# A change to a kernel

A Trainium2 kernel in Tile for eight cores. Each change is traced through the code before it is run; then its result is given, and at the end why.

## The inputs

From the reference program:

~~~python
D_MODEL = 1024
BATCH = 1
SEQ = 256
DEPTH = 2
N_Q_HEADS = 8
N_KV_HEADS = 2
HEAD_DIM = 128
Q_GROUP = N_Q_HEADS // N_KV_HEADS
ATTN_WIDTH = N_Q_HEADS * HEAD_DIM
KV_WIDTH = N_KV_HEADS * HEAD_DIM
ROPE_AXIS_DIM = HEAD_DIM // 2
ROPE_THETA = 10000.0
GRID_W = 64
Q_BLOCK = 128
LRU_WIDTH = D_MODEL
LRU_BLOCKS = 8
LRU_BLOCK_W = LRU_WIDTH // LRU_BLOCKS
CONV_WIDTH = 4
CONV_PAD_LEFT = 2
CONV_PAD_RIGHT = 1
LRU_C = 8.0
N_BRANCHES = 2
IN_WIDTH = ATTN_WIDTH + 2 * KV_WIDTH + 2 * LRU_WIDTH + N_BRANCHES * D_MODEL
D_FF = 2816
N_EXPERTS = 8
TOP_K = 2
EXPERT_FF = 3584
N_DENSE = (DEPTH + 1) // 2
N_MOE = DEPTH // 2
N_MOD = 6
NORM_EPS = 1e-6
kernel_name = "hybrid_rglru_gqa_axialrope_moe_encoder"
~~~

The reference program's inputs, by name, type and shape, before any split over the cores:

~~~text
x: bfloat16 [1, 256, 1024]
c: bfloat16 [1, 1024]
w_mod: bfloat16 [2, 1024, 6144]
b_mod: bfloat16 [2, 6144]
w_in: bfloat16 [2, 1024, 5632]
q_norm_gain: bfloat16 [2, 128]
k_norm_gain: bfloat16 [2, 128]
conv_w: bfloat16 [2, 4, 1024]
conv_b: bfloat16 [2, 1024]
lru_w_a: bfloat16 [2, 2, 8, 128, 128]
lru_b_a: bfloat16 [2, 2, 1024]
lru_w_x: bfloat16 [2, 2, 8, 128, 128]
lru_b_x: bfloat16 [2, 2, 1024]
lru_lambda: bfloat16 [2, 2, 1024]
w_o_attn: bfloat16 [2, 1024, 1024]
w_o_lru: bfloat16 [2, 1024, 1024]
w_out: bfloat16 [2, 1024, 1024]
ffn_w_gate: bfloat16 [1, 1024, 2816]
ffn_w_up: bfloat16 [1, 1024, 2816]
ffn_w_down: bfloat16 [1, 2816, 1024]
router_w: bfloat16 [1, 1024, 8]
router_b: bfloat16 [1, 8]
moe_w_gate: bfloat16 [1, 8, 1024, 3584]
moe_w_up: bfloat16 [1, 8, 1024, 3584]
moe_w_down: bfloat16 [1, 8, 3584, 1024]
final_gain: bfloat16 [1024]
~~~

## The kernel

This version passes the check below. Parts that the changes do not touch are left out, as marked.

~~~python
import math
import numpy as np
import ml_dtypes
import concourse.tile as tile
import concourse.bass as bass
from concourse import mybir
ALL = ("core_a", "core_b", "hbm")
BF = mybir.dt.bfloat16
F32 = mybir.dt.float32
ACT = mybir.ActivationFunctionType
OP = mybir.AluOpType
GROUPS = [list(range(8))]
EPS = 1e-6
P = 128
S = 256
def input_shard_spec():
    return {
        "w_mod": (None, None, ALL),
        "conv_w": (None, None, ALL),
        "conv_b": (None, ALL),
        "lru_w_a": (None, None, ALL, None, None),
        "lru_w_x": (None, None, ALL, None, None),
        "lru_b_a": (None, None, ALL),
        "lru_b_x": (None, None, ALL),
        "lru_lambda": (None, None, ALL),
        "w_o_attn": (None, None, ALL),
        "w_o_lru": (None, None, ALL),
        "w_out": (None, None, ALL),
# ... lines 29 to 37 stand in the diff
    inv = np.exp(-math.log(10000.0) * (2.0 * f / 64)).astype(np.float32)
    t = np.arange(256)
    ang = np.stack([(t // 64)[:, None] * inv, (t % 64)[:, None] * inv], axis=1)
    cos = np.stack([np.cos(ang)] * 2, axis=2).reshape(256, 128)
    sin = np.stack([-np.sin(ang), np.sin(ang)], axis=2).reshape(256, 128)
    cos = cos.reshape(2, 128, 128).transpose(1, 0, 2).reshape(128, 256)
    sin = sin.reshape(2, 128, 128).transpose(1, 0, 2).reshape(128, 256)
    ident = np.eye(128)
    ones = np.ones((128, 128))
    sel = np.zeros((128, 2, 32))
# ... lines 48 to 56 stand in the diff
    out = outs[0]
    V, A, G, T, SY = nc.vector, nc.scalar, nc.gpsimd, nc.tensor, nc.sync
    cb_np, cf_np = _consts()
    cbd = nc.inline_tensor(cb_np, name="cb_const")
    cfd = nc.inline_tensor(cf_np, name="cf_const")
    pid = nc.partition_id()
    from contextlib import ExitStack
# ... lines 64 to 98 stand in the diff
        rows2 = pb.tile([P, P], BF, name="rows2")
        xtok = pb.tile([P, 2, 1024], BF, name="hT", tag="hT", bufs=1)
        A.dma_start(out=cb[:], in_=cbd[:, :])
        A.dma_start(out=rows[0:8, :], in_=ins["c"].rearrange("o (k p) -> (o k) p", p=P))
        A.dma_start(out=rows[8:104, :], in_=ins["b_mod"].rearrange("l (k p) -> (l k) p", p=P))
        wmod = []
        for l in range(2):
            wm = pb.tile([P, 8, 768], BF, name=f"wmod{l}")
            wmod.append(wm)
        SY.dma_start(out=wmod[0][:, 0:4, :], in_=ins["w_mod"][0, 0:512].rearrange("(k p) f -> p k f", p=P))
        SY.dma_start(out=wmod[0][:, 4:8, :], in_=ins["w_mod"][0, 512:1024].rearrange("(k p) f -> p k f", p=P))
        A.dma_start(out=xtok[:], in_=ins["x"][0].rearrange("(t p) f -> p t f", p=P))
        A.dma_start(out=cf[:], in_=cfd[:, :])
        A.dma_start(out=rows2[0:8, :], in_=ins["conv_w"].rearrange("l j f -> (l j) f"))
        A.dma_start(out=rows2[8:10, :], in_=ins["conv_b"][:, :])
        A.dma_start(out=rows2[10:14, :], in_=ins["lru_b_a"].rearrange("l d f -> (l d) f"))
        A.dma_start(out=rows2[14:18, :], in_=ins["lru_b_x"].rearrange("l d f -> (l d) f"))
        A.dma_start(out=rows2[18:22, :], in_=ins["lru_lambda"].rearrange("l d f -> (l d) f"))
        grow = pb.tile([P, 2, 2, 128], BF, name="grow")
        A.dma_start(out=grow[:, 0], in_=ins["q_norm_gain"].rearrange("(o l) d -> o l d", o=1).broadcast_to([P, 2, 128]))
        A.dma_start(out=grow[:, 1], in_=ins["k_norm_gain"].rearrange("(o l) d -> o l d", o=1).broadcast_to([P, 2, 128]))
        def load_win(l):
            w = pb.tile([P, 8, 7, 128], BF, name="win", tag="win", bufs=1)
            kv = pid // 4
            for i, off in enumerate([pid * 128 + 1536, pid * 128, kv * 128 + 1024, kv * 128 + 1280,
                                     pid * 128 + 2560, pid * 128 + 3584, pid * 128 + 4608]):
                SY.dma_start(out=w[:, :, i, :], in_=ins["w_in"][l, :, bass.ds(off, 128)].rearrange("(k p) f -> p k f", p=P))
            return w
        def load_lru(l):
            w = pb.tile([P, 4, 128], BF, name="lruw", tag="lruw", bufs=2)
            SY.dma_start(out=w[:, 0:2, :], in_=ins["lru_w_a"][l, :, 0].rearrange("d i j -> i d j"))
            SY.dma_start(out=w[:, 2:4, :], in_=ins["lru_w_x"][l, :, 0].rearrange("d i j -> i d j"))
            return w
        def load_wo(l):
            w = pb.tile([P, 3, 8, 128], BF, name="wo", tag="wo", bufs=1)
            for i, n in enumerate(["w_o_attn", "w_o_lru", "w_out"]):
                SY.dma_start(out=w[:, i], in_=ins[n][l].rearrange("(k p) f -> p k f", p=P))
# ... lines 136 to 139 left out
        SY.dma_start(out=wmod[1][:, 0:4, :], in_=ins["w_mod"][1, 0:512].rearrange("(k p) f -> p k f", p=P))
        SY.dma_start(out=wmod[1][:, 4:8, :], in_=ins["w_mod"][1, 512:1024].rearrange("(k p) f -> p k f", p=P))
# ... lines 142 to 144 left out
        SY.dma_start(out=wfg[:], in_=ins["ffn_w_gate"][0].rearrange("(k p) f -> p k f", p=P))
        SY.dma_start(out=wfu[:], in_=ins["ffn_w_up"][0].rearrange("(k p) f -> p k f", p=P))
        SY.dma_start(out=wfd[:, 0:2, :], in_=ins["ffn_w_down"][0, 0:256].rearrange("(k p) f -> p k f", p=P))
        SY.dma_start(out=wfd[0:96, 2, :], in_=ins["ffn_w_down"][0, 256:352])
        pr = ps([P, 104], BF)
        T.transpose(pr[:], rows[0:104, :], ident[0:104, 0:104])
        vecs = pb.tile([P, 104], F32, name="vecs")
        V.tensor_copy(out=vecs[:], in_=pr[:])
        pr2 = ps([P, 22], BF)
        T.transpose(pr2[:], rows2[0:22, :], ident[0:22, 0:22])
        vec2 = pb.tile([P, 22], F32, name="vec2")
        V.tensor_copy(out=vec2[:], in_=pr2[:])
        cth = pb.tile([P, 8], F32, name="cth")
        A.activation(out=cth[:], in_=vecs[:, 0:8], func=ACT.Tanh, scale=0.5)
        cact2 = pb.tile([P, 8], F32, name="cact2")
        V.scalar_tensor_tensor(out=cact2[:], in0=cth[:], scalar=1.0, in1=vecs[:, 0:8], op0=OP.add, op1=OP.mult)
        cact = pb.tile([P, 8], BF, name="cact")
        V.tensor_scalar(out=cact[:], in0=cact2[:], scalar1=0.5, scalar2=None, op0=OP.mult)
        lam = vec2[:, 18:22]
        sp_a = pb.tile([P, 4], F32, name="sp_a")
        V.scalar_tensor_tensor(out=sp_a[:], in0=lam, scalar=-1.0, in1=lam, op0=OP.mult, op1=OP.min)
        sp_e = pb.tile([P, 4], F32, name="sp_e")
        A.activation(out=sp_e[:], in_=sp_a[:], func=ACT.Exp)
        sp_l = pb.tile([P, 4], F32, name="sp_l")
        A.activation(out=sp_l[:], in_=sp_e[:], func=ACT.Ln, bias=1.0)
        sp_m = pb.tile([P, 4], F32, name="sp_m")
        V.tensor_scalar(out=sp_m[:], in0=lam, scalar1=-1.0, scalar2=0.0, op0=OP.mult, op1=OP.max)
# ... lines 172 to 174 left out
        V.tensor_tensor(out=c4f, in0=sp_m[:], in1=sp_l[:], op=OP.add)
        V.tensor_scalar(out=c4f, in0=c4f, scalar1=4.0, scalar2=None, op0=OP.mult)
        V.tensor_scalar(out=c4n[:].rearrange("p l d -> p (l d)"), in0=c4f, scalar1=-1.0, scalar2=None, op0=OP.mult)
        c2 = pb.tile([P, 2, 2], F32, name="c2")
        c2b = pb.tile([P, 2, 2], F32, name="c2b")
        V.tensor_scalar(out=c2[:].rearrange("p l d -> p (l d)"), in0=c4f, scalar1=0.5, scalar2=None, op0=OP.mult)
        V.tensor_scalar(out=c2b[:].rearrange("p l d -> p (l d)"), in0=c4f, scalar1=0.5 * (1 + 1e-6), scalar2=None, op0=OP.mult)
        hb = pb.tile([P, 8], F32, name="hb")
        V.tensor_scalar(out=hb[:], in0=vec2[:, 10:18], scalar1=0.5, scalar2=None, op0=OP.mult)
        gcos = pb.tile([P, 2, 2, 2, 128], F32, name="gcos")
        gsin = pb.tile([P, 2, 2, 2, 128], F32, name="gsin")
        for l in range(2):
            for t in range(2):
                for i in range(2):
                    gr = grow[:, i, l, :]
                    G.tensor_tensor(out=gcos[:, l, t, i], in0=cosR[:, t * 128:(t + 1) * 128], in1=gr, op=OP.mult)
                    G.tensor_tensor(out=gsin[:, l, t, i].rearrange("p (a h f) -> p a h f", a=2, h=2),
# ... lines 192 to 194 left out
        for l in range(2):
            for j in range(4):
                G.tensor_scalar(out=diag[:, l, j], in0=ident, scalar1=vec2[:, 4 * l + j:4 * l + j + 1], scalar2=None, op0=OP.mult)
        def all_gather(dst, src, pattern="R p f -> S p R f"):
            with tc.collective(replica_groups=GROUPS, shared_outs=[dst], sems=1) as cc:
                (recv,) = cc.sems
                inc = cc.remote_dma_broadcast_einops(dst, src, remote_sem=recv, repeat=pattern)
                cc.wait_inc(recv, inc, acquire=[dst])
        def all_to_all(dst, src, pattern):
            with tc.collective(replica_groups=GROUPS, shared_outs=[dst], sems=1) as cc:
                (recv,) = cc.sems
                inc = cc.remote_dma_broadcast_einops(dst, src, remote_sem=recv, rearrange=pattern)
                cc.wait_inc(recv, inc, acquire=[dst])
        sc32, shT, gown = [], [], []
        def do_mod(l):
            pm = ps([P, 6])
            for j in range(6):
                for k in range(8):
                    T.matmul(pm[:, j:j + 1], wmod[l][:, k, j * 128:(j + 1) * 128], cact[:, k:k + 1], start=(k == 0), stop=(k == 7))
            mine = pb.tile([P, 6], F32, name=f"modmine{l}")
            V.tensor_copy(out=mine[:], in_=pm[:])
            raw = pb.tile([P, 8, 6], F32, name=f"modraw{l}")
            all_gather(raw[:], mine[:])
            m = modT[l]
            mf = m[:].rearrange("p a b -> p (a b)")
            V.tensor_tensor(out=mf, in0=raw[:].rearrange("p a b -> p (a b)"), in1=vecs[:, 8 + 48 * l:8 + 48 * (l + 1)], op=OP.add)
            s32 = pa.tile([P, 2, 8], F32, name=f"sc32_{l}")
            for i, ty in enumerate((1, 4)):
                V.tensor_scalar(out=s32[:, i, :], in0=mf[:, ty * 8:ty * 8 + 8], scalar1=1.0, scalar2=32.0, op0=OP.add, op1=OP.mult)
            sc32.append(s32)
            shT.append([mf[:, 0:8], mf[:, 24:32]])
            go = pa.tile([P, 6], F32, name=f"gown{l}")
            V.tensor_copy(out=go[:], in_=mf.rearrange("p (t k) -> p t k", k=8)[:, :, bass.ds(pid, 1)].rearrange("p t o -> p (t o)"))
            g1h = pa.tile([P, 1], F32, name=f"g1h{l}")
            V.tensor_scalar(out=g1h[:], in0=go[:, 2:3], scalar1=0.5, scalar2=None, op0=OP.mult)
            gown.append((g1h, go[:, 5:6]))
        do_mod(0)
        xT = pb.tile([P, 8, S], BF, name="xT", tag="xT", bufs=2)
        for k in range(8):
            pt = ps([P, S], BF)
            for t in range(2):
                T.transpose(pt[:, t * 128:(t + 1) * 128], xtok[:, t, k * 128:(k + 1) * 128], ident)
            if k % 2 == 0:
                V.tensor_copy(out=xT[:, k, :], in_=pt[:])
            else:
# ... lines 240 to 245 stand in the diff
            pcol = ps([P, 2])
            sq = pool.tile([P, 8, S], BF, name="sq", tag="mh", bufs=1)
            for k in range(8):
                if k % 2 == 0:
                    A.activation(out=sq[:, k], in_=x[:, k, :], func=ACT.Square)
                else:
                    V.tensor_tensor(out=sq[:, k], in0=x[:, k, :], in1=x[:, k, :], op=OP.mult)
            for t in range(2):
                for k in range(8):
                    T.matmul(pcol[:, t:t + 1], sq[:, k, t * 128:(t + 1) * 128], ones[:, 0:1], start=(k == 0), stop=(k == 7))
            rc = pool.tile([P, 2], F32, name="rc", tag="rc", bufs=2)
            V.tensor_scalar(out=rc[:], in0=pcol[:], scalar1=1024 * EPS, scalar2=None, op0=OP.add)
            rcol = pool.tile([P, 2], F32, name="rcol", tag="rcol", bufs=2)
            G.tensor_tensor(out=rcol[:], in0=rc[:], in1=mhalf, op=OP.pow)
            dg_ = pool.tile([P, 2, 128], F32, name="rdg", tag="rdg", bufs=1)
            for t in range(2):
                V.tensor_scalar(out=dg_[:, t], in0=identf, scalar1=rcol[:, t:t + 1], scalar2=None, op0=OP.mult)
            prow = ps([P, S])
            T.matmul(prow[:], onesf[:], dg_[:].rearrange("p t f -> p (t f)"), start=True, stop=True)
            rsb = pool.tile([P, S], F32, name="rsb", tag="rsb", bufs=2)
            V.tensor_copy(out=rsb[:], in_=prow[:])
            for k in range(8):
                t1 = pool.tile([P, S], F32, name="nt", tag="nt", bufs=2)
                V.scalar_tensor_tensor(out=t1[:], in0=x[:, k, :], scalar=sc32[l][:, which, k:k + 1], in1=rsb[:], op0=OP.mult, op1=OP.mult)
                A.activation(out=h[:, k, :], in_=t1[:], func=ACT.Identity, bias=shT[l][which][:, k:k + 1])
            return h, rsb
        share = {"h0": "T0", "h1": "T1", "g2": "t1_q", "g3": "t2_q",
                 "xg": "nt2", "m0": "gt0", "m1": "gt1"}
        def tmp(shape, dt, name, bufs=1):
            name = share.get(name, name)
            return pb.tile(shape, dt, name=name, tag=name, bufs=bufs)
        def mixer(l, x, win, wo):
            h, _ = norm_mod(pb, x, l, 0)
            def proj(i):
                p_ = ps([P, S])
                for k in range(8):
                    T.matmul(p_[:], win[:, k, i, :], h[:, k, :], start=(k == 0), stop=(k == 7))
                return p_
            pxr = proj(0)
            xrp = tmp([P, 260], BF, "xrp")
            G.memset(xrp[:, 0:2], 0.0)
            G.memset(xrp[:, 258:260], 0.0)
            V.tensor_copy(out=xrp[:, 2:258], in_=pxr[:])
            pc = ps([P, S])
            for j in range(4):
                T.matmul(pc[:], diag[:, l, j], xrp[:, j:j + 256], start=(j == 0), stop=(j == 3))
            xc = tmp([P, S], BF, "xc")
            V.tensor_scalar(out=xc[:], in0=pc[:], scalar1=vec2[:, 8 + l:9 + l], scalar2=None, op0=OP.add)
            vt = tmp([P, 2, 128], BF, "vt")
            qkr = tmp([P, 2, 2, 128], BF, "qkr")
            for t in range(2):
                pq = ps([P, 3, 128])
                for k in range(8):
                    T.matmul(pq[:].rearrange("p a f -> p (a f)"), h[:, k, t * 128:(t + 1) * 128],
                             win[:, k, 1:4, :].rearrange("p a f -> p (a f)"), start=(k == 0), stop=(k == 7))
                A.activation(out=vt[:, t], in_=pq[:, 2], func=ACT.Copy)
                s2 = tmp([P, 2], F32, "s2", 2)
                jk = tmp([P, 128], BF, "jk", 2)
                for i in range(2):
                    A.activation(out=jk[:], in_=pq[:, i], func=ACT.Square, accum_out=s2[:, i:i + 1])
                V.tensor_scalar(out=s2[:], in0=s2[:], scalar1=1.0 / 128, scalar2=EPS, op0=OP.mult, op1=OP.add)
                r2 = tmp([P, 2], F32, "r2", 2)
                G.tensor_tensor(out=r2[:], in0=s2[:], in1=mhalf, op=OP.pow)
                qn = tmp([P, 2, 128], F32, "qn", 2)
                for i in range(2):
                    V.tensor_scalar(out=qn[:, i], in0=pq[:, i], scalar1=r2[:, i:i + 1], scalar2=None, op0=OP.mult)
                t1 = tmp([P, 2, 128], F32, "t1_q")
                V.tensor_tensor(out=t1[:], in0=qn[:], in1=gcos[:, l, t], op=OP.mult)
                t2 = tmp([P, 2, 128], F32, "t2_q")
# ... lines 315 to 317 left out
                V.tensor_tensor(out=qkr[:, t], in0=t1[:], in1=t2[:], op=OP.add)
            qkT = tmp([P, 2, S], BF, "qkT")
            pqk = ps([P, 2, S], BF)
# ... lines 321 to 336 left out
            pt = tmp([P, 2, S], BF, "pT")
            ptp = [ps([P, S], BF) for _ in range(2)]
            for t in range(2):
                psc = ps([P, S])
                T.matmul(psc[:], qkT[:, 0, t * 128:(t + 1) * 128], qkT[:, 1], start=True, stop=True)
                mx = tmp([P, 1], F32, "mx", 2)
                V.reduce_max(out=mx[:], in_=psc[:], axis=mybir.AxisListType.X)
                nb = tmp([P, 1], F32, "nb", 2)
                V.tensor_scalar(out=nb[:], in0=mx[:], scalar1=-(128 ** -0.5), scalar2=None, op0=OP.mult)
                pe = tmp([P, S], BF, "pe", 2)
                sm = tmp([P, 1], F32, "sm", 2)
                A.activation(out=pe[:], in_=psc[:], func=ACT.Exp, scale=128 ** -0.5, bias=nb[:], accum_out=sm[:])
                rs_ = tmp([P, 1], F32, "rsm", 2)
                V.reciprocal(out=rs_[:], in_=sm[:])
                pn = tmp([P, S], BF, "pn", 2)
                V.tensor_scalar(out=pn[:], in0=pe[:], scalar1=rs_[:], scalar2=None, op0=OP.mult)
                for c in range(2):
                    T.transpose(ptp[c][:, t * 128:(t + 1) * 128], pn[:, c * 128:(c + 1) * 128], ident)
            for c in range(2):
                V.tensor_copy(out=pt[:, c], in_=ptp[c][:])
            po = ps([P, S])
            for c in range(2):
                T.matmul(po[:], vt[:, c], pt[:, c], start=(c == 0), stop=(c == 1))
            ot = tmp([P, S], BF, "ot")
            A.activation(out=ot[:], in_=po[:], func=ACT.Copy)
            ag_o = pb.tile([P, 8, S], BF, name="ag_o", tag="ag_o", bufs=1)
            all_gather(ag_o[:], ot[:])
            hs = []
            for d in range(2):
                a_ = tmp([P, S], F32, f"a{d}")
                A.activation(out=a_[:], in_=thr[d][:], func=ACT.Exp, scale=c4n[:, l, d:d + 1], bias=c4n[:, l, d:d + 1])
                Tt = tmp([P, S], F32, f"T{d}")
                A.activation(out=Tt[:], in_=thr[d][:], func=ACT.Tanh, scale=c2[:, l, d:d + 1], bias=c2b[:, l, d:d + 1])
                sT = tmp([P, S], F32, f"thr{d}")
                A.activation(out=sT[:], in_=Tt[:], func=ACT.Sqrt)
                v_ = thi[d]
                V.scalar_tensor_tensor(out=v_[:], in0=thi[d][:], scalar=1.0, in1=xc[:], op0=OP.add, op1=OP.mult)
                V.scalar_tensor_tensor(out=sT[:], in0=a_[:], scalar=1.0, in1=sT[:], op0=OP.add, op1=OP.mult)
                u_ = tmp([P, S], F32, f"u{d}")
                V.tensor_tensor(out=u_[:], in0=sT[:], in1=v_[:], op=OP.mult)
                h_ = tmp([P, S], F32, f"h{d}")
                if d == 0:
                    V.tensor_tensor_scan(out=h_[:], data0=a_[:], data1=u_[:], initial=0.0, op0=OP.mult, op1=OP.add)
                else:
                    V.tensor_tensor_scan(out=h_[:, ::-1], data0=a_[:, ::-1], data1=u_[:, ::-1], initial=0.0, op0=OP.mult, op1=OP.add)
                hs.append(h_)
            pg = proj(4)
            xg = tmp([P, S], F32, "xg")
            A.activation(out=xg[:], in_=pg[:], func=ACT.Copy)
            g2 = tmp([P, S], F32, "g2")
            A.activation(out=g2[:], in_=pg[:], func=ACT.Square, scale=math.sqrt(0.044715))
            g3 = tmp([P, S], F32, "g3")
            V.scalar_tensor_tensor(out=g3[:], in0=g2[:], scalar=1.0, in1=xg[:], op0=OP.add, op1=OP.mult)
            gth = tmp([P, S], F32, "gth")
            A.activation(out=gth[:], in_=g3[:], func=ACT.Tanh, scale=math.sqrt(2.0 / math.pi))
            gl = tmp([P, S], F32, "gl")
            V.scalar_tensor_tensor(out=gl[:], in0=gth[:], scalar=1.0, in1=xg[:], op0=OP.add, op1=OP.mult)
            hsum = tmp([P, S], F32, "hsum")
            G.tensor_tensor(out=hsum[:], in0=hs[0][:], in1=hs[1][:], op=OP.add)
            yl = tmp([P, S], BF, "yl")
            V.scalar_tensor_tensor(out=yl[:], in0=hsum[:], scalar=0.25, in1=gl[:], op0=OP.mult, op1=OP.mult)
            ag_l = pb.tile([P, 8, S], BF, name="ag_l", tag="ag_l", bufs=1)
            all_gather(ag_l[:], yl[:])
            gts = []
            for i in range(2):
                pg_ = proj(5 + i)
                t_ = tmp([P, S], F32, f"gt{i}")
                A.activation(out=t_[:], in_=pg_[:], func=ACT.Tanh, scale=0.5)
                gts.append(t_)
            ms = []
            for i, ag in enumerate((ag_o, ag_l)):
                py = ps([P, S])
                for k in range(8):
                    T.matmul(py[:], wo[:, i, k, :], ag[:, k, :], start=(k == 0), stop=(k == 7))
                m_ = gts[i]
                V.scalar_tensor_tensor(out=m_[:], in0=gts[i][:], scalar=1.0, in1=py[:], op0=OP.add, op1=OP.mult)
                ms.append(m_)
            mg = tmp([P, S], BF, "mg")
            V.tensor_tensor(out=mg[:], in0=ms[0][:], in1=ms[1][:], op=OP.add)
            ag_m = pb.tile([P, 8, S], BF, name="ag_o", tag="ag_o", bufs=1)
            all_gather(ag_m[:], mg[:])
# ... lines 418 to 438 stand in the diff
            w_ = 128 if j < 2 else 96
            pg = ps([P, S])
            pu = ps([P, S])
# ... lines 442 to 450 stand in the diff
        for o in range(8):
            pd = ps([P, S])
            for j in range(3):
                w_ = 128 if j < 2 else 96
                T.matmul(pd[:], wfd[0:w_, j, o * 128:(o + 1) * 128], hid[0:w_, j, :], start=(j == 0), stop=(j == 2))
            if o % 2 == 0:
                V.tensor_copy(out=part[:, o, :], in_=pd[:])
            else:
                A.activation(out=part[:, o, :], in_=pd[:], func=ACT.Copy)
        rcv = pb.tile([P, 8, S], BF, name="ag_l", tag="ag_l", bufs=1)
        all_to_all(rcv[:], part[:], "R p S f -> S p R f")
        psum = ps([P, S])
# ... lines 463 to 533 stand in the diff
        SY.dma_start(out=gain_bc[:], in_=ins["final_gain"].rearrange("(o f) -> o f", o=1).broadcast_to([32, 1024]))
        yr = pd_.tile([P, 2, 1024], BF, name="yr")
        all_to_all(yr[:], yp, "R (S b) t f -> S (R b) t f")
        xr_ = pd_.tile([32, 1024], F32, name="xr_")
        g2r = pd_.tile([32, 1024], F32, name="g2r")
        for hf in range(2):
            px = ps([32, 512], BF)
            pgx = ps([32, 512])
            for kk in range(4):
                k = hf * 4 + kk
                T.transpose(px[:, kk * 128:(kk + 1) * 128], xo[:, k, :], ident)
                dg = pd_.tile([P, P], F32, name="dg", tag="dg", bufs=2)
                V.tensor_scalar(out=dg[:], in0=identf, scalar1=modT[1][:].rearrange("p a b -> p (a b)")[:, 40 + k:41 + k], scalar2=None, op0=OP.mult)
                T.matmul(pgx[:, kk * 128:(kk + 1) * 128], onesf[:, 0:32], dg[:], start=True, stop=True)
            V.tensor_copy(out=xr_[:, hf * 512:(hf + 1) * 512], in_=px[:])
            V.tensor_copy(out=g2r[:, hf * 512:(hf + 1) * 512], in_=pgx[:])
        xf = pd_.tile([32, 1024], F32, name="xf")
        st = pd_.tile([32, 2], F32, name="st")
        junk = pd_.tile([32, 1024], F32, name="junk")
        for hf in range(2):
            pf = ps([32, 512])
            for t in range(2):
                T.matmul(pf[:], sel[:, t, :], yr[:, t, hf * 512:(hf + 1) * 512], start=(t == 0), stop=(t == 1))
            sl = slice(hf * 512, (hf + 1) * 512)
            V.tensor_tensor(out=xf[:, sl], in0=pf[:], in1=g2r[:, sl], op=OP.mult)
            V.tensor_tensor(out=xf[:, sl], in0=xf[:, sl], in1=xr_[:, sl], op=OP.add)
            A.activation(out=junk[:, sl], in_=xf[:, sl], func=ACT.Square, accum_out=st[:, hf:hf + 1])
        rf = pd_.tile([32, 1], F32, name="rf")
        V.tensor_tensor(out=rf[:], in0=st[:, 0:1], in1=st[:, 1:2], op=OP.add)
        V.tensor_scalar(out=rf[:], in0=rf[:], scalar1=1.0 / 1024, scalar2=EPS, op0=OP.mult, op1=OP.add)
        G.tensor_tensor(out=rf[:], in0=rf[:], in1=mhalf[0:32, 0:1], op=OP.pow)
        fo = pd_.tile([32, 1024], BF, name="fo")
        V.scalar_tensor_tensor(out=fo[:], in0=xf[:], scalar=rf[:], in1=gain_bc[:], op0=OP.mult, op1=OP.mult)
        fall = pd_.tile([32, 8, 1024], BF, name="fall")
        all_gather(fall[:], fo[:])
        SY.dma_start(out=out[0].rearrange("(r p) f -> p r f", p=32), in_=fall[:])
~~~

## The check

Each version is built for the chip and then run in the instruction-level simulator with its race detector on. The run must end, and the outputs must be finite and agree with the reference within bounds. A version can fail by a data race, a semaphore race, a deadlock, NaN or inf, wrong values, a read of memory that it has not written, or a refusal by the build. The simulator fills memory that was never written with NaN and refuses most reads of bytes that still belong to an earlier tile. Tile gives a tile its slot at its first write; tiles of one tag take their slots in the order in which the code first writes them, while other ready work may be reordered; a deadlock over slots is found when the kernel is built.

## Change 1, to the kernel above

~~~diff
--- before.py
+++ after.py
@@ -29,9 +29,9 @@
         "ffn_w_gate": (None, None, ALL),
         "ffn_w_up": (None, None, ALL),
         "ffn_w_down": (None, ALL, None),
-        "moe_w_gate": (None, ALL, None, None),
-        "moe_w_up": (None, ALL, None, None),
-        "moe_w_down": (None, ALL, None, None),
+        "moe_w_gate": (None, ("core_a",), None, ("core_b", "hbm")),
+        "moe_w_up": (None, ("core_a",), None, ("core_b", "hbm")),
+        "moe_w_down": (None, ("core_a",), ("core_b", "hbm"), None),
     }
 def _consts():
     f = np.arange(32)
@@ -48,9 +48,14 @@
     for p in range(128):
         for tt in range(2):
             sel[p, tt, (p % 16) * 2 + tt] = 1.0
-    cb = np.concatenate([ident, ones, sel.reshape(128, 64)], axis=1).astype(ml_dtypes.bfloat16)
-    iota8 = np.tile(np.arange(8), (128, 1))
-    cf = np.concatenate([cos, sin, ident, iota8, np.full((128, 2), -0.5)], axis=1).astype(np.float32)
+    before = np.triu(np.ones((128, 128)), 1)
+    cb = np.concatenate([ident, ones, sel.reshape(128, 64), before], axis=1).astype(ml_dtypes.bfloat16)
+    iota8 = np.arange(8)
+    slot1 = np.arange(256) + 1
+    e4 = np.arange(4)
+    jj = np.repeat(np.arange(7), 4)
+    rowc = np.concatenate([slot1, 64 * e4 + 1, 192 - 64 * e4, np.ones(4), jj])
+    cf = np.concatenate([cos, sin, ident, np.tile(iota8, (128, 1)), np.full((128, 2), -0.5), np.tile(rowc, (128, 1))], axis=1).astype(np.float32)
     return cb, cf
 def kernel(tc, ins, outs):
     nc = tc.nc
@@ -64,35 +69,31 @@
     with ExitStack() as es:
         es.enter_context(nc.allow_low_precision("bf16 operands"))
         pa = es.enter_context(tc.sbuf_pool(name="pa", bufs=1))
-        pp = es.enter_context(tc.psum_pool(name="pp", bufs=8))
+        pp = es.enter_context(tc.psum_pool(name="pp", bufs=4))
         def ps(shape, dt=F32):
             return pp.tile(shape, dt, name="ps", tag="ps")
         def pst(pool, shape, dt, name, bufs=None):
             return pool.tile(shape, dt, name=name, tag=name, bufs=bufs) if bufs else pool.tile(shape, dt, name=name, tag=name)
-        cb = pa.tile([P, 320], BF, name="cb")
-        cf = pa.tile([P, 650], F32, name="cf")
+        cb = pa.tile([P, 448], BF, name="cb")
+        cf = pa.tile([P, 946], F32, name="cf")
         ident, ones = cb[:, 0:128], cb[:, 128:256]
         sel = cb[:, 256:320].rearrange("p (t m) -> p t m", t=2)
         cosR, sinR, identf, iota8, mhalf = cf[:, 0:256], cf[:, 256:512], cf[:, 512:640], cf[:, 640:648], cf[:, 648:650]
+        before = cb[:, 320:448]
+        iotaS, slotA, slotD, ones4, jc = cf[:, 650:906], cf[:, 906:910], cf[:, 910:914], cf[:, 914:918], cf[:, 918:946]
         onesf = pa.tile([P, P], F32, name="onesf")
         G.memset(onesf[:], 1.0)
         gain_bc = None
         modT = [pa.tile([P, 8, 6], F32, name=f"modT{l}") for l in range(2)]
         NROW = 8 + 96 + 2 * (4 + 1 + 2 + 2 + 2) + 4
         xown = [pa.tile([P, S], F32, name=f"xown{i}") for i in range(2)]
-        moeW = []
-        for j in range(7):
-            moeW.append(pa.tile([P, 4096], BF, name=f"mw{j}"))
-        def moe_src(i):
-            j, r = divmod(i, 2)
-            if i < 14:
-                w = ins["moe_w_gate"] if r == 0 else ins["moe_w_up"]
-                return w[0, 0, :, j * 512:(j + 1) * 512].rearrange("(k p) f -> p k f", p=P)
-            j = i - 14
-            return ins["moe_w_down"][0, 0, j * 512:(j + 1) * 512, :].rearrange("(k p) f -> p k f", p=P)
+        Wg = pa.tile([P, 4, 8, 896], BF, name="Wg")
+        x3k = pa.tile([P, 8, S], BF, name="x3k")
+        rwhl = pa.tile([P, 2, 8, 8], BF, name="rwhl")
+        lcst = pa.tile([P, 8], F32, name="lcst")
         def moe_load(i, t):
-            kk = 8 if i < 14 else 4
-            return SY.dma_start(out=t[:].rearrange("p (k f) -> p k f", k=kk), in_=moe_src(i))
+            e, w = i % 4, ("moe_w_gate", "moe_w_up", "moe_w_down")[i // 4]
+            return SY.dma_start(out=t[:, e], in_=ins[w][0, e].rearrange("(k p) f -> p k f", p=P))
         pb_cm = tc.sbuf_pool(name="pb", bufs=1)
         pb = pb_cm.__enter__()
         rows = pb.tile([P, P], BF, name="rows")
@@ -240,6 +241,26 @@
                 A.activation(out=xT[:, k, :], in_=pt[:], func=ACT.Copy)
         V.tensor_copy(out=xown[0][:], in_=xT[:, bass.ds(pid, 1), :].rearrange("p o t -> p (o t)"))
         do_mod(1)
+        rwt = pb.tile([P, 8, 8], BF, name="rwt")
+        A.dma_start(out=rwt[:], in_=ins["router_w"][0].rearrange("(k p) e -> p k e", p=P))
+        rbt = pb.tile([P, 8], BF, name="rbt")
+        A.dma_start(out=rbt[:], in_=ins["router_b"].broadcast_to([P, 8]))
+        m1f = modT[1][:].rearrange("p a b -> p (a b)")
+        sc2p = pa.tile([P, 8], F32, name="sc2p")
+        V.tensor_scalar(out=sc2p[:], in0=m1f[:, 32:40], scalar1=1.0, scalar2=None, op0=OP.add)
+        rwf = pb.tile([P, 8, 8], F32, name="rwf")
+        V.tensor_tensor(out=rwf[:], in0=rwt[:], in1=sc2p[:].rearrange("p (k o) -> p k o", o=1).broadcast_to([P, 8, 8]), op=OP.mult)
+        V.tensor_copy(out=rwhl[:, 0], in_=rwf[:])
+        V.tensor_tensor(out=rwhl[:, 1], in0=rwf[:], in1=rwhl[:, 0], op=OP.subtract)
+        rsh = pb.tile([P, 8, 8], F32, name="rsh")
+        V.tensor_tensor(out=rsh[:], in0=rwt[:], in1=m1f[:, 24:32].rearrange("p (k o) -> p k o", o=1).broadcast_to([P, 8, 8]), op=OP.mult)
+        rss = pb.tile([P, 8], F32, name="rss")
+        V.reduce_sum(out=rss[:], in_=rsh[:].rearrange("p k e -> p e k"), axis=mybir.AxisListType.X)
+        plc = ps([P, 8])
+        T.matmul(plc[:], onesf[:], rss[:], start=True, stop=True)
+        V.tensor_tensor(out=lcst[:], in0=plc[:], in1=rbt[:], op=OP.add)
+        giota = pa.tile([P, 4], F32, name="giota")
+        V.tensor_copy(out=giota[:], in_=iota8[:, bass.ds((pid // 4) * 4, 4)])
         cur = [0]
         def norm_mod(pool, x, l, which):
             h = pool.tile([P, 8, S], BF, name="hT", tag="hT", bufs=1)
@@ -418,21 +439,22 @@
             pm = ps([P, S])
             for k in range(8):
                 T.matmul(pm[:], wo[:, 2, k, :], ag_m[:, k, :], start=(k == 0), stop=(k == 7))
-            return update(pm, gown[l][0][:])
-        def update(psum, g, pool=None):
+            return update(pm, gown[l][0][:], x3k if l == 1 else None)
+        def update(psum, g, nx=None):
             src, dst = xown[cur[0]], xown[1 - cur[0]]
             V.scalar_tensor_tensor(out=dst[:], in0=psum[:], scalar=g, in1=src[:], op0=OP.mult, op1=OP.add)
             xb = tmp([P, S], BF, "xb")
             V.tensor_copy(out=xb[:], in_=dst[:])
             cur[0] = 1 - cur[0]
-            nx = (pool or pb).tile([P, 8, S], BF, name="xT", tag="xT", bufs=2)
+            if nx is None:
+                nx = pb.tile([P, 8, S], BF, name="xT", tag="xT", bufs=2)
             all_gather(nx[:], xb[:])
             return nx
         x1 = mixer(0, xT, win, wo)
         win1 = load_win(1)
         wo1 = load_wo(1)
-        for i in range(7):
-            moe_load(i, moeW[i])
+        for i in range(4):
+            moe_load(i, Wg)
         h, _ = norm_mod(pb, x1, 0, 1)
         hid = pb.tile([P, 3, S], BF, name="fhid")
         for j in range(3):
@@ -442,9 +464,9 @@
             for p_, wt in ((pg, wfg), (pu, wfu)):
                 for k in range(8):
                     T.matmul(p_[0:w_, :], wt[:, k, j * 128:j * 128 + w_], h[:, k, :], start=(k == 0), stop=(k == 7))
-            th = tmp([P, S], F32, "fth", 2)
+            th = tmp([P, S], F32, "fth")
             A.activation(out=th[0:w_], in_=pg[0:w_], func=ACT.Tanh, scale=0.5)
-            t1 = tmp([P, S], F32, "ft1", 2)
+            t1 = tmp([P, S], F32, "ft1")
             V.scalar_tensor_tensor(out=t1[0:w_], in0=th[0:w_], scalar=1.0, in1=pg[0:w_], op0=OP.add, op1=OP.mult)
             V.scalar_tensor_tensor(out=hid[0:w_, j, :], in0=t1[0:w_], scalar=0.5, in1=pu[0:w_], op0=OP.mult, op1=OP.mult)
         part = pb.tile([P, 8, S], BF, name="hT", tag="hT", bufs=1)
@@ -463,71 +485,188 @@
         for r in range(8):
             T.matmul(psum[:], ident, rcv[:, r, :], start=(r == 0), stop=(r == 7))
         x2 = update(psum, gown[0][1])
-        x3 = mixer(1, x2, win1, wo1)
-        x3k = pa.tile([P, 8, S], BF, name="x3k")
-        G.tensor_copy(out=x3k[:], in_=x3[:])
+        mixer(1, x2, win1, wo1)
         pb_cm.__exit__(None, None, None)
         pc_cm = tc.sbuf_pool(name="pc", bufs=1, reuse_waits="tile")
         pc_ = pc_cm.__enter__()
-        for i in range(7, 21):
-            t = pc_.tile([P, 4096], BF, name=f"mw{i}")
-            moeW.append(t)
-            moe_load(i, t)
-        rwt = pc_.tile([P, 8, 8], BF, name="rwt")
-        SY.dma_start(out=rwt[:], in_=ins["router_w"][0].rearrange("(k p) e -> p k e", p=P))
-        rbt = pc_.tile([P, 8], BF, name="rbt")
-        SY.dma_start(out=rbt[:], in_=ins["router_b"].broadcast_to([P, 8]))
-        h, _ = norm_mod(pc_, x3k, 1, 1)
-        hp = h[:].rearrange("p k (q t) -> p k t q", t=2)
-        cw = pc_.tile([P, 2], F32, name="cw")
-        for t in range(2):
-            pl = ps([P, 8])
-            for k in range(8):
-                T.matmul(pl[:], hp[:, k, t], rwt[:, k, :], start=(k == 0), stop=(k == 7))
-            lg = pc_.tile([P, 8], F32, name="lg", tag="lg", bufs=1)
-            V.tensor_tensor(out=lg[:], in0=pl[:], in1=rbt[:], op=OP.add)
-            m8 = pc_.tile([P, 8], F32, name="m8", tag="m8", bufs=1)
-            V.max(out=m8[:], in_=lg[:])
-            ix = pc_.tile([P, 8], mybir.dt.uint32, name="ix", tag="ix", bufs=2)
-            V.max_index(out=ix[:], in_max=m8[:], in_values=lg[:])
-            ixf = pc_.tile([P, 2], F32, name="ixf", tag="ixf", bufs=2)
-            V.tensor_copy(out=ixf[:], in_=ix[:, 0:2])
-            nm = pc_.tile([P, 1], F32, name="nm", tag="nm", bufs=2)
-            V.tensor_scalar(out=nm[:], in0=m8[:, 0:1], scalar1=-1.0, scalar2=None, op0=OP.mult)
-            ee = pc_.tile([P, 2], F32, name="ee", tag="ee", bufs=2)
-            es_ = pc_.tile([P, 1], F32, name="es", tag="es", bufs=2)
-            A.activation(out=ee[:], in_=m8[:, 0:2], func=ACT.Exp, bias=nm[:], accum_out=es_[:])
-            V.reciprocal(out=es_[:], in_=es_[:])
-            hit = pc_.tile([P, 2], F32, name="hit", tag="hit", bufs=2)
-            V.tensor_scalar(out=hit[:], in0=ixf[:], scalar1=iota8[:, bass.ds(pid, 1)], scalar2=es_[:], op0=OP.is_equal, op1=OP.mult)
-            V.tensor_tensor(out=hit[:], in0=hit[:], in1=ee[:], op=OP.mult)
-            V.reduce_sum(out=cw[:, t:t + 1], in_=hit[:], axis=mybir.AxisListType.X)
+        def ct(shape, dt, name, bufs=1):
+            return pc_.tile(shape, dt, name=name, tag=name, bufs=bufs)
+        Wu = pc_.tile([P, 4, 8, 896], BF, name="Wu")
+        Wd = pc_.tile([P, 4, 7, 1024], BF, name="Wd")
+        for i in range(8):
+            moe_load((4, 8, 5, 9, 6, 10, 7, 11)[i], Wd if i % 2 else Wu)
         xo = pa.tile([P, 8, 32], BF, name="xo")
         V.tensor_copy(out=xo[:], in_=x3k[:, :, bass.ds(pid * 32, 32)])
-        mh = pc_.tile([P, 28, S], BF, name="mh", tag="mh", bufs=1)
-        for jj in range(7):
-            wg = moeW[2 * jj][:].rearrange("p (k f) -> p k f", k=8)
-            wu = moeW[2 * jj + 1][:].rearrange("p (k f) -> p k f", k=8)
-            for q in range(4):
-                pg = ps([P, S])
-                pu = ps([P, S])
-                for p_, wt in ((pg, wg), (pu, wu)):
+        xp = x3k[:].rearrange("p k (q t) -> p k t q", t=2)
+        pl = ps([P, 2, 8])
+        for t in range(2):
+            for i in range(2):
+                for k in range(8):
+                    T.matmul(pl[:, t], xp[:, k, t], rwhl[:, i, k], start=(i == 0 and k == 0), stop=(i == 1 and k == 7))
+        ss = ct([P, 2], F32, "ss")
+        ptk = []
+        jk = ct([P, 1024], BF, "jk")
+        for t in range(2):
+            p_ = ps([P, 1024], BF)
+            for k in range(8):
+                T.transpose(p_[:, k * 128:(k + 1) * 128], xp[:, k, t], ident)
+            A.activation(out=jk[:], in_=p_[:], func=ACT.Square, accum_out=ss[:, t:t + 1])
+            ptk.append(p_)
+        V.tensor_scalar(out=ss[:], in0=ss[:], scalar1=1.0 / 1024, scalar2=EPS, op0=OP.mult, op1=OP.add)
+        rs = ct([P, 2], F32, "rs")
+        G.tensor_tensor(out=rs[:], in0=ss[:], in1=mhalf, op=OP.pow)
+        xtk = ct([P, 2, 1024], BF, "xtk")
+        lg = ct([P, 2, 8], F32, "lg")
+        m8 = ct([P, 2, 8], F32, "m8")
+        ix = ct([P, 2, 8], mybir.dt.uint32, "ix")
+        for t in range(2):
+            V.scalar_tensor_tensor(out=lg[:, t], in0=pl[:, t], scalar=rs[:, t:t + 1], in1=lcst[:], op0=OP.mult, op1=OP.add)
+            V.max(out=m8[:, t], in_=lg[:, t])
+            V.max_index(out=ix[:, t], in_max=m8[:, t], in_values=lg[:, t])
+            A.activation(out=xtk[:, t], in_=ptk[t][:], func=ACT.Copy, scale=rs[:, t:t + 1])
+        ixf = ct([P, 2, 2], F32, "ixf")
+        V.tensor_copy(out=ixf[:], in_=ix[:, :, 0:2])
+        hit = ct([P, 2, 2, 4], BF, "hit")
+        for i in range(2):
+            V.tensor_tensor(out=hit[:, i], in0=giota[:].rearrange("p (o e) -> p o e", o=1).broadcast_to([P, 2, 4]),
+                            in1=ixf[:, :, i:i + 1].broadcast_to([P, 2, 4]), op=OP.is_equal)
+        M = ct([P, 2, 4], BF, "M")
+        V.tensor_tensor(out=M[:], in0=hit[:, 0], in1=hit[:, 1], op=OP.add)
+        pcm = ps([P, 3, 4])
+        T.matmul(pcm[:, 0], before, M[:, 0], start=True, stop=True)
+        T.matmul(pcm[:, 1], ones, M[:, 0], start=True, stop=False)
+        T.matmul(pcm[:, 1], before, M[:, 1], start=False, stop=True)
+        T.matmul(pcm[:, 2], ones, M[:, 0], start=True, stop=False)
+        T.matmul(pcm[:, 2], ones, M[:, 1], start=False, stop=True)
+        nb = ct([P, 4], F32, "nb")
+        V.tensor_scalar(out=nb[:], in0=pcm[:, 2], scalar1=64.0, scalar2=None, op0=OP.is_gt)
+        for lim in (128.0, 192.0):
+            V.scalar_tensor_tensor(out=nb[:], in0=pcm[:, 2], scalar=lim, in1=nb[:], op0=OP.is_gt, op1=OP.add)
+        cinc = ct([P, 4], F32, "cinc")
+        V.tensor_tensor_scan(out=cinc[:], data0=ones4, data1=nb[:], initial=0.0, op0=OP.mult, op1=OP.add)
+        dd = ct([P, 4], F32, "dd")
+        V.tensor_tensor(out=dd[:], in0=cinc[:], in1=nb[:], op=OP.subtract)
+        V.scalar_tensor_tensor(out=dd[:], in0=dd[:], scalar=64.0, in1=slotD, op0=OP.mult, op1=OP.add)
+        def o24(a):
+            return a.rearrange("p (o e) -> p o e", o=1).broadcast_to([P, 2, 4])
+        s1 = ct([P, 2, 4], F32, "s1")
+        V.scalar_tensor_tensor(out=s1[:], in0=pcm[:, 0:2], scalar=64.0, in1=o24(dd[:]), op0=OP.is_ge, op1=OP.mult)
+        V.tensor_tensor(out=s1[:], in0=s1[:], in1=pcm[:, 0:2], op=OP.add)
+        V.tensor_tensor(out=s1[:], in0=s1[:], in1=o24(slotA), op=OP.add)
+        V.tensor_tensor(out=s1[:], in0=s1[:], in1=M[:], op=OP.mult)
+        def b64(a):
+            return a.rearrange("p t (e o) -> p t e o", o=1).broadcast_to([P, 2, 4, 64])
+        oh = ct([P, 2, 4, 64], BF, "oh")
+        iS4 = iotaS.rearrange("p (o e s) -> p o e s", o=1, e=4)
+        for t in range(2):
+            V.tensor_tensor(out=oh[:, t:t + 1], in0=iS4, in1=s1[:, t:t + 1].rearrange("p t (e o) -> p t e o", o=1).broadcast_to([P, 1, 4, 64]), op=OP.is_equal)
+        df = ct([P, 2, 1], F32, "df")
+        V.tensor_tensor(out=df[:], in0=m8[:, :, 0:1], in1=m8[:, :, 1:2], op=OP.subtract)
+        dth = ct([P, 2, 1], F32, "dth")
+        A.activation(out=dth[:], in_=df[:], func=ACT.Tanh, scale=0.5)
+        cw = ct([P, 2, 4], F32, "cw")
+        V.tensor_tensor(out=cw[:], in0=hit[:, 0], in1=hit[:, 1], op=OP.subtract)
+        V.tensor_tensor(out=cw[:], in0=cw[:], in1=dth[:].broadcast_to([P, 2, 4]), op=OP.mult)
+        V.tensor_tensor(out=cw[:], in0=cw[:], in1=M[:], op=OP.add)
+        V.tensor_scalar(out=cw[:], in0=cw[:], scalar1=0.25, scalar2=None, op0=OP.mult)
+        ej = ct([1, 7, 4], F32, "ej")
+        V.tensor_tensor(out=ej[:], in0=cinc[0:1, :].rearrange("p (o e) -> p o e", o=1).broadcast_to([1, 7, 4]),
+                        in1=jc[0:1, :].rearrange("p (j e) -> p j e", j=7), op=OP.is_le)
+        er = ct([1, 8], F32, "er")
+        V.reduce_sum(out=er[:, 1:8], in_=ej[:], axis=mybir.AxisListType.X)
+        V.tensor_scalar(out=er[:, 1:8], in0=er[:, 1:8], scalar1=3.0, scalar2=None, op0=OP.min)
+        V.tensor_copy(out=er[:, 0:1], in_=cinc[0:1, 3:4])
+        il = ct([1, 8], mybir.dt.int32, "il")
+        V.tensor_copy(out=il[:], in_=er[:])
+        sh2 = m1f[:, 24:32]
+        def modulate(dst, src, k):
+            if k % 2 == 0:
+                A.activation(out=dst, in_=src, func=ACT.Identity, scale=sc2p[:, k:k + 1], bias=sh2[:, k:k + 1])
+            else:
+                V.tensor_scalar(out=dst, in0=src, scalar1=sc2p[:, k:k + 1], scalar2=sh2[:, k:k + 1], op0=OP.mult, op1=OP.add)
+        acc = [[pp.tile([P, 512], F32, name="acc", tag="acc", bufs=4) for _ in range(2)] for _ in range(2)]
+        def transposed_weights(w, dst, n):
+            p_ = ps([64, n, 2, 128], BF)
+            for e in range(n):
+                for t in range(2):
+                    T.transpose(p_[:, e, t], w[:, t, e], ident)
+            V.tensor_copy(out=dst, in_=p_[:])
+        hs = ct([P, 8, 256], BF, "hs")
+        for kk in range(4):
+            pgt = ps([P, 2, 256])
+            for i in range(2):
+                k = 2 * kk + i
+                for t in range(2):
+                    T.matmul(pgt[:, i], xtk[:, t, k * 128:(k + 1) * 128], oh[:, t].rearrange("p e s -> p (e s)"), start=(t == 0), stop=(t == 1))
+            for i in range(2):
+                modulate(hs[:, 2 * kk + i], pgt[:, i], 2 * kk + i)
+        cwo = ct([P, 2, 4, 64], BF, "cwo")
+        V.tensor_tensor(out=cwo[:], in0=oh[:], in1=b64(cw[:]), op=OP.mult)
+        C = ct([64, 4, 2, 128], BF, "C")
+        transposed_weights(cwo, C[:], 4)
+        def expert(wg, wu, wd, h, c, first, last):
+            pg = ps([P, 7, 64])
+            pu = ps([P, 7, 64])
+            for p_, w in ((pg, wg), (pu, wu)):
+                for j in range(7):
                     for k in range(8):
-                        T.matmul(p_[:], wt[:, k, q * 128:(q + 1) * 128], h[:, k, :], start=(k == 0), stop=(k == 7))
-                th = pc_.tile([P, S], F32, name="fth", tag="fth", bufs=2)
-                A.activation(out=th[:], in_=pg[:], func=ACT.Tanh, scale=0.5)
-                t1 = pc_.tile([P, S], F32, name="ft1", tag="ft1", bufs=2)
-                V.scalar_tensor_tensor(out=t1[:], in0=th[:], scalar=1.0, in1=pg[:], op0=OP.add, op1=OP.mult)
-                V.scalar_tensor_tensor(out=mh[:, 4 * jj + q, :], in0=t1[:], scalar=0.5, in1=pu[:], op0=OP.mult, op1=OP.mult)
-        mhp = mh[:].rearrange("p k (q t) -> p k t q", t=2)
-        py = [[ps([P, 512]) for _ in range(2)] for _ in range(2)]
+                        T.matmul(p_[:, j], w(k, j), h(k), start=(k == 0), stop=(k == 7))
+            th = ct([P, 7, 64], F32, "mth")
+            A.activation(out=th[:], in_=pg[:], func=ACT.Tanh, scale=0.5)
+            t1 = ct([P, 7, 64], F32, "mt1")
+            V.scalar_tensor_tensor(out=t1[:], in0=th[:], scalar=1.0, in1=pg[:], op0=OP.add, op1=OP.mult)
+            hid = ct([P, 7, 64], BF, "hid", 2)
+            V.tensor_tensor(out=hid[:], in0=t1[:], in1=pu[:], op=OP.mult)
+            py = ps([P, 8, 64])
+            for d in range(8):
+                for j in range(7):
+                    T.matmul(py[:, d], wd(j, d), hid[:, j], start=(j == 0), stop=(j == 6))
+            yT = ct([P, 8, 64], BF, "yT", 2)
+            A.activation(out=yT[:], in_=py[:], func=ACT.Copy)
+            pt = ps([64, 1024], BF)
+            for d in range(8):
+                T.transpose(pt[:, d * 128:(d + 1) * 128], yT[:, d], ident)
+            ys = ct([64, 1024], BF, "ys", 2)
+            A.activation(out=ys[:, 0:512], in_=pt[:, 0:512], func=ACT.Copy)
+            V.tensor_copy(out=ys[:, 512:1024], in_=pt[:, 512:1024])
+            for t in range(2):
+                for hf in range(2):
+                    T.matmul(acc[t][hf][:], c[:, t], ys[:, hf * 512:(hf + 1) * 512], start=first, stop=last)
+        for e in range(4):
+            expert(lambda k, j: Wg[:, e, k, j * 128:(j + 1) * 128], lambda k, j: Wu[:, e, k, j * 128:(j + 1) * 128],
+                   lambda j, d: Wd[:, e, j, d * 128:(d + 1) * 128], lambda k: hs[:, k, e * 64:(e + 1) * 64], C[:, e], e == 0, e == 3)
+        ET = mybir.EngineType
+        nov = nc.values_load(il[0:1, 0:1], engines=[ET.PE, ET.Activation, ET.DVE, ET.Pool], min_val=0, max_val=7)
+        ehot = [nc.values_load(il[0:1, 1 + j:2 + j], engines=[ET.PE, ET.DVE], min_val=0, max_val=3) for j in range(7)]
+        def overflow(j):
+            if j == 7:
+                return
+            with tc.If(nov > j):
+                e = bass.ds(ehot[j], 1)
+                oj = ct([P, 2, 1, 64], BF, "oj")
+                V.scalar_tensor_tensor(out=oj[:], in0=s1[:, :, e].rearrange("p t (e o) -> p t e o", o=1).broadcast_to([P, 2, 1, 64]), scalar=-(256.0 + 64 * j),
+                                       in1=iotaS[:, 0:64].rearrange("p (o e s) -> p o e s", o=1, e=1).broadcast_to([P, 2, 1, 64]), op0=OP.add, op1=OP.is_equal)
+                cj = ct([P, 2, 1, 64], BF, "cj")
+                V.tensor_tensor(out=cj[:], in0=oj[:], in1=cw[:, :, e].rearrange("p t (e o) -> p t e o", o=1).broadcast_to([P, 2, 1, 64]), op=OP.mult)
+                hj = ct([P, 8, 64], BF, "hj")
+                pgt = ps([P, 8, 64])
+                for k in range(8):
+                    for t in range(2):
+                        T.matmul(pgt[:, k], xtk[:, t, k * 128:(k + 1) * 128], oj[:, t, 0], start=(t == 0), stop=(t == 1))
+                for k in range(8):
+                    modulate(hj[:, k], pgt[:, k], k)
+                cT = ct([64, 1, 2, 128], BF, "cT")
+                transposed_weights(cj, cT[:], 1)
+                expert(lambda k, i: Wg[:, e, k, i * 128:(i + 1) * 128].rearrange("p o f -> p (o f)"),
+                       lambda k, i: Wu[:, e, k, i * 128:(i + 1) * 128].rearrange("p o f -> p (o f)"),
+                       lambda i, d: Wd[:, e, i, d * 128:(d + 1) * 128].rearrange("p o f -> p (o f)"),
+                       lambda k: hj[:, k], cT[:, 0], False, True)
+                overflow(j + 1)
+        overflow(0)
         yp = x3k[:].rearrange("p k s -> p (k s)").rearrange("p (t f) -> p t f", t=2)
         for t in range(2):
-            for hf in range(2):
-                for ch in range(28):
-                    wd = moeW[14 + ch // 4][:].rearrange("p (k f) -> p k f", k=4)
-                    T.matmul(py[t][hf][:], mhp[:, ch, t], wd[:, ch % 4, hf * 512:(hf + 1) * 512], start=(ch == 0), stop=(ch == 27))
-                V.tensor_scalar(out=yp[:, t, hf * 512:(hf + 1) * 512], in0=py[t][hf][:], scalar1=cw[:, t:t + 1], scalar2=None, op0=OP.mult)
+            V.tensor_copy(out=yp[:, t, 0:512], in_=acc[t][0][:])
+            A.activation(out=yp[:, t, 512:1024], in_=acc[t][1][:], func=ACT.Copy)
         pc_cm.__exit__(None, None, None)
         pd_ = es.enter_context(tc.sbuf_pool(name="pd", bufs=1, reuse_waits="tile"))
         gain_bc = pd_.tile([32, 1024], BF, name="gain_bc")
~~~

### Trace

1. The hunks in order.
   - Shard spec: `moe_w_*` now split experts over `core_a` and the FF axis over `core_b`, `hbm`.
   - `_consts`: `before`, `slot1`, `e4`, `jj` appended; `cb` is 448 wide, `cf` 946.
   - Pools: `pp` has `bufs=4`. `moeW` (seven 8192 B tiles) becomes `Wg`; `x3k`, `rwhl`, `lcst` are in `pa`.
   - Router prologue: `rwt`, `rbt`, `rwf`, `rsh`, `rss` in `pb`; `sc2p`, `giota` in `pa`.
   - `update`: can gather into `x3k`; four `moe_load` calls fill `Wg`.
   - FFN: `fth`, `ft1` drop to one buffer.
   - MoE: dense loop replaced by routing, compaction to 64 slots per expert, four `expert` calls and nested `tc.If` overflow blocks; new tag `acc` with 4 banks.

2. Constants. `rowc` has 256+4+4+4+28 = 296 columns and 650+296 = 946. The slices 650:906, 906:910, 910:914, 914:918 and 918:946 match it. `cb` is 128+128+64+128 = 448. Both agree.

3. Sharding. The weight view gives 4 experts and 3584/4 = 896 columns, if `core_a` has 2 members. `Wg[:, e]` is [128, 8, 896], and `Wd[:, e]` has 896/128 = 7 row blocks. `giota` starts at `(pid // 4) * 4`, the same four experts. Shapes fit.

4. PSUM banks. `ps` holds 4 and `acc` 4, so 8 in total. In the mixer the first writes run psc(0), ptp[0], ptp[1], psc(1): four, with psc(0) freed after its Exp. In routing `pl`, two `p_` and `pcm` are four. `pgt` then reuses `pl`'s bank, free after `lg`. In `expert` the four are `pg`, `pu`, `py`, `pt`, and the next `pg` waits for readers that do not depend on it. The lines 321-336 are left out, so their bank use is not judged.

5. Does a `start=True` in a shared bank destroy a partial sum? The Trainium skill's page on PSUM says `first_mm` clears bits over the bank and leaves data. `pcm[:, 1]` finishes its two matmuls before `pcm[:, 2]` starts, and `pl`, `pgt`, `py` are also sequential groups. `acc[t][hf]` has its own bank, starts at e = 0, and overflow adds with `start=False` while the bits are still set. No partial sum is lost.

6. Slot arithmetic. `before[p,m]` is 1 for m > p, so `pcm[:, 0]` is the rank in half 0 and `pcm[:, 1]` adds half 0's total. Rank 0 of expert 2 gets 0+129, which `slot1` matches at index 128. Rank 64 gets 64+64e+1+192−64e+64·excl = 257+64·excl; block j subtracts 256+64j, leaving 1. Unrouted tokens are 0 after `M`, and no iota is 0. The largest block count for 512 assignments is 193+193+65+61, giving 3+3+1 = 7, equal to `max_val=7`. The expert of block j is the number of `cinc` ≤ j, clamped at 3. Right on first, middle and last trips.

7. Weights and logits. `cw` becomes (M ± tanh(df/2))·0.25. Half of that is the two-way softmax and half replaces the 0.5 of the SiLU. The router uses x·(1+scale)·w in high and low bf16 parts, times `rs`, plus `lcst`, which holds shift·w summed by `onesf` plus bias. It equals the old form.

8. Operands. `lg`, `s1`, `t1` and `hid` each take one PSUM input. The added GpSimd `tensor_tensor` touches only `ss`, `mhalf`, `rs`, in SBUF. Transposes write bf16 in even contiguous runs. `ehot` is loaded for PE and DVE, the only engines that index by it; ACT never uses `e`. Legal as printed. How the builder treats an `If` whose value is not loaded on SP is not printed.

9. Overwrite: `yp` aliases `x3k`. Its readers, `xo`, `pl` and the transposes, all precede it, and Tile tracks them. Closed.

10. Space in `pb` with `pa`. `pa` in bytes: cb 896, cf 3784 (3808 padded), onesf 512, modT 384, xown 2048, Wg 57344, x3k 4096, rwhl 256, lcst 32, sc32 128, gown 64, g1h 64, sc2p 32, giota 32, xo 512: 70208. The visible `pb` tags sum to about 141856, so about 212064. The Trainium skill's SBUF page gives 224 − 16 = 208 KiB usable, 212992. It fits narrowly, and only because `fth` and `ft1` lost 2048 B; hidden tags could change this figure.

11. Space in `pc` with `pa`: does it fit as well? Large tiles: Wu 57344 and Wd 57344 = 114688. Then jk 2048, xtk 4096, oh 1024, hs 4096, cwo 1024, C 2048, mth 1792, mt1 1792, hid 2×896, yT 2×1024, ys 2×2048, oj 256, cj 256, hj 1024, cT 512: 27904. Fewer partitions save nothing, since C, ys and cT still reserve their bytes on all 128. Small tiles padded to 32 B: lg, m8, ix 192; ej 128; fourteen others 448: 768. Sum 143360.

12. With `pa` the total is 70208 + 143360 = 213568, which is 576 above 212992. Is padding the cause? Unpadded, `pa` is 70096 and the small tiles are 576, giving 143168; 213264 is still 272 above. Each `ct` tag has its own slot, so no lifetime shares bytes.

13. Check of the method on the passing code. `pa` there is 68416; `pc` has 114688 for weights, hT 4096, mh 14336, rdg 1024, rsb, nt, fth, ft1 2048 each and small tiles 768, so 143104. The total of 211520 fits. The sum method agrees with a pass before and gives an overrun now: `cf`, `cb` and the new `pa` constants cost 1792, and `pc` gained 256.

14. Weighing. The routing arithmetic and operands hold up. The earliest fault is the byte total of `pa` plus `pc`, met while building on every schedule. The margin is small and the usable size is stated only as approximately 208 KiB, so some doubt remains. The forecast is that the build refuses the kernel for lack of SBUF space. If the limit is slightly wider, the `s1[:, :, e]` indexing is closed by the clamp `scalar1=3.0`.

Verdict before the run: the build refuses it (chance of passing: 40 in 100).

### Result

The version was refused by the build.

~~~text
ValueError: Not enough space for pool "pc" with 140 kb per partition, max_allocated=0 in MemoryType.SB. There was 139.28125 kb per partition left
Pool allocated at kernel.py:548
~~~

## Why change 1 failed

Another version passed the same check. Against the failing version:

~~~diff
--- before.py
+++ after.py
@@ -505,17 +505,16 @@
                     T.matmul(pl[:, t], xp[:, k, t], rwhl[:, i, k], start=(i == 0 and k == 0), stop=(i == 1 and k == 7))
         ss = ct([P, 2], F32, "ss")
         ptk = []
-        jk = ct([P, 1024], BF, "jk")
+        xtk = ct([P, 2, 1024], BF, "xtk")
         for t in range(2):
             p_ = ps([P, 1024], BF)
             for k in range(8):
                 T.transpose(p_[:, k * 128:(k + 1) * 128], xp[:, k, t], ident)
-            A.activation(out=jk[:], in_=p_[:], func=ACT.Square, accum_out=ss[:, t:t + 1])
+            A.activation(out=xtk[:, t], in_=p_[:], func=ACT.Square, accum_out=ss[:, t:t + 1])
             ptk.append(p_)
         V.tensor_scalar(out=ss[:], in0=ss[:], scalar1=1.0 / 1024, scalar2=EPS, op0=OP.mult, op1=OP.add)
         rs = ct([P, 2], F32, "rs")
         G.tensor_tensor(out=rs[:], in0=ss[:], in1=mhalf, op=OP.pow)
-        xtk = ct([P, 2, 1024], BF, "xtk")
         lg = ct([P, 2, 8], F32, "lg")
         m8 = ct([P, 2, 8], F32, "m8")
         ix = ct([P, 2, 8], mybir.dt.uint32, "ix")
@@ -634,7 +633,7 @@
                     T.matmul(acc[t][hf][:], c[:, t], ys[:, hf * 512:(hf + 1) * 512], start=first, stop=last)
         for e in range(4):
             expert(lambda k, j: Wg[:, e, k, j * 128:(j + 1) * 128], lambda k, j: Wu[:, e, k, j * 128:(j + 1) * 128],
-                   lambda j, d: Wd[:, e, j, d * 128:(d + 1) * 128], lambda k: hs[:, k, e * 64:(e + 1) * 64], C[:, e], e == 0, e == 3)
+                   lambda j, d: Wd[:, e, j, d * 128:(d + 1) * 128], lambda k: hs[:, k, e * 64:(e + 1) * 64], C[:, e], e == 0, False)
         ET = mybir.EngineType
         nov = nc.values_load(il[0:1, 0:1], engines=[ET.PE, ET.Activation, ET.DVE, ET.Pool], min_val=0, max_val=7)
         ehot = [nc.values_load(il[0:1, 1 + j:2 + j], engines=[ET.PE, ET.DVE], min_val=0, max_val=3) for j in range(7)]
@@ -660,9 +659,14 @@
                 expert(lambda k, i: Wg[:, e, k, i * 128:(i + 1) * 128].rearrange("p o f -> p (o f)"),
                        lambda k, i: Wu[:, e, k, i * 128:(i + 1) * 128].rearrange("p o f -> p (o f)"),
                        lambda i, d: Wd[:, e, i, d * 128:(d + 1) * 128].rearrange("p o f -> p (o f)"),
-                       lambda k: hj[:, k], cT[:, 0], False, True)
+                       lambda k: hj[:, k], cT[:, 0], False, False)
                 overflow(j + 1)
         overflow(0)
+        zr = ct([1, 512], BF, "zr")
+        G.memset(zr[:], 0.0)
+        for t in range(2):
+            for hf in range(2):
+                T.matmul(acc[t][hf][:], zr[:, 0:128], zr[:], start=False, stop=True)
         yp = x3k[:].rearrange("p k s -> p (k s)").rearrange("p (t f) -> p t f", t=2)
         for t in range(2):
             V.tensor_copy(out=yp[:, t, 0:512], in_=acc[t][0][:])
~~~

The build refuses the version while placing pool `pc`. The large weights are `Wu` and `Wd`, 57344 bytes per partition each. The larger `ct` tiles add 27904, among them `jk = ct([P, 1024], BF, "jk")` at 2048, and the small tiles padded to 32 bytes add 768. The sum is 143360 bytes, exactly the message's 140 kb.

The message leaves 139.28125 kb, which is 142624 bytes, so 736 are missing. `pa` is still open at that point with `Wg` (57344), `x3k` and the widened `cb` and `cf`. Its printed tiles come to 70208 bytes. The Trainium skill's roughly 208 KiB (212992) minus 142624 is 70368, so 160 bytes are not explained by printed lines.

The rule is in the code and the message: each `ct` name is its own tag with its own slots, and the slots of `pc` must fit beside the open pool `pa`.

The repair drops `jk` and lets Square write its unused values into `xtk[:, t]`, which the later scaled Copy overwrites. That frees 2048 bytes, and `zr = ct([1, 512], BF, "zr")` takes back 1024. `pc` becomes 142336 bytes and fits with 288 to spare, a real cure.

On a chip. The build refuses this version, so no program exists and nothing reaches a chip.

The trace in hindsight. The forecast was right, by the right cause; steps 11 and 12 decided it. Step 11's 143360 equals the message's 140 kb exactly.

Step 12 is false in "576 above 212992": by the message the shortfall is 143360 − 142624 = 736. The missing 160 bytes lie outside the printed `pa` tiles or in the limit, which the skill gives only approximately.

Step 10's `pb` figure rested on left-out lines; the message names `pc`, and the passing version leaves the tiles of `pa` and `pb` as they are, so `pb` did fit. Step 3's member count of `core_a` was a guess, and the passing version supports it. Step 8's doubt over the `If` value is settled for the check, since the same `nov` load stands in the passing version. Step 5's overflow matmuls after a group's `stop=True` were not run; the repair replaces that form.

To carry over. When a change trades tiles between pools open at the same time, add each tag's padded bytes times its buffers over all the pools open together. When the printed sum lies within about 1 KiB of an approximate limit, count scratch outputs such as `jk` too.
